# A change to a kernel

A Trainium2 kernel in Tile. Each change is traced through the code before it is run; then its result is given, and at the end why.

## The inputs

From the reference program:

~~~python
D_MODEL = 1024
BATCH = 1
SEQ = 256
DEPTH = 4
N_MEM = 256
HEAD_DIM = 64
N_MIX_HEADS = 12
MIX_WIDTH = N_MIX_HEADS * HEAD_DIM
N_MEM_HEADS = 4
MEM_WIDTH = N_MEM_HEADS * HEAD_DIM
D_FF = 2816
CHUNK = 128
BLOCK_Q = 128
ROPE_THETA = 10000.0
DILATED_GROUPS = ((128, 1), (512, 4), (2048, 16))
HEADS_PER_DIL_GROUP = N_MIX_HEADS // len(DILATED_GROUPS)
DIL_OUT_WIDTH = HEADS_PER_DIL_GROUP * HEAD_DIM
RMS_EPS = 1e-6
LN_EPS = 1e-5
NEG_INF = -1e30
ATTN_SCALE = HEAD_DIM ** -0.5
MAX_POS_OFFSET = 1024
N_NORMS = 6
N_A = (DEPTH + 2) // 3
N_B = (DEPTH + 1) // 3
N_C = DEPTH // 3
A_IN = 2 * MIX_WIDTH + MEM_WIDTH
A_OUT = MIX_WIDTH + MEM_WIDTH
B_IN = 3 * MIX_WIDTH + MEM_WIDTH
B_OUT = DIL_OUT_WIDTH + MEM_WIDTH
C_IN = 3 * MIX_WIDTH + N_MIX_HEADS + MEM_WIDTH
C_OUT = MIX_WIDTH + MEM_WIDTH
kernel_name = 'hybrid_interleaved_gmlp_dilated_fox_macaron'
_drawn_inputs = setup_inputs
def setup_inputs(seed: int = 0) -> dict:
    key = jax.random.key(seed)
    ks = jax.random.split(key, 20)
    f32 = jnp.float32
    def dense(k, shape, fan_in):
        return jax.random.normal(k, shape, f32) * fan_in ** -0.5
    def gain(k, shape):
        return 1.0 + 0.02 * jax.random.normal(k, shape, f32)
    x = jax.random.normal(ks[0], (BATCH, SEQ, D_MODEL), f32)
    mem = jax.random.normal(ks[1], (BATCH, N_MEM, D_MODEL), f32)
    offset = jax.random.randint(ks[2], (BATCH, 1), 0, MAX_POS_OFFSET, dtype=jnp.int32)
    positions = (offset + jnp.arange(SEQ, dtype=jnp.int32)[None, :]).astype(jnp.int32)
    return {
        'x': x,
        'mem': mem,
        'positions': positions,
        'norm_g': gain(ks[3], (DEPTH, N_NORMS, D_MODEL)),
        'mem_norm_g': gain(ks[4], (DEPTH, D_MODEL)),
        'w_mem_kv': dense(ks[5], (DEPTH, D_MODEL, 2 * MEM_WIDTH), D_MODEL),
        'ffn_w_gate_up': dense(ks[6], (DEPTH, 2, D_MODEL, 2 * D_FF), D_MODEL),
        'ffn_w_down': dense(ks[7], (DEPTH, 2, D_FF, D_MODEL), D_FF),
        'a_w_in': dense(ks[8], (N_A, D_MODEL, A_IN), D_MODEL),
        'a_spatial_w': dense(ks[9], (N_A, N_MIX_HEADS, CHUNK, CHUNK), CHUNK),
        'a_spatial_b': gain(ks[10], (N_A, N_MIX_HEADS, CHUNK)),
        'a_v_norm_g': gain(ks[11], (N_A, MIX_WIDTH)),
        'a_w_out': dense(ks[12], (N_A, A_OUT, D_MODEL), A_OUT),
        'b_w_in': dense(ks[13], (N_B, D_MODEL, B_IN), D_MODEL),
        'b_w_out': dense(ks[14], (N_B, B_OUT, D_MODEL), B_OUT),
        'c_w_in': dense(ks[15], (N_C, D_MODEL, C_IN), D_MODEL),
        'c_forget_bias': jax.random.uniform(ks[16], (N_C, N_MIX_HEADS), f32, 1.0, 5.0),
        'c_w_out': dense(ks[17], (N_C, C_OUT, D_MODEL), C_OUT),
    }
def setup_inputs(seed=0):
    import zlib
    import numpy as np
    out = dict(_drawn_inputs(seed))
    spreads = {}
    factors = {'mem_norm_g': 7.029, 'a_spatial_b': 3.575, 'a_v_norm_g': 5.807}
    for name, (base, spread) in spreads.items():
        noise = np.random.default_rng([zlib.crc32(name.encode()), seed]).standard_normal(out[name].shape)
        drawn = base * np.exp(spread * noise) if base else spread * noise
        out[name] = __import__('jax').numpy.asarray(drawn.astype(out[name].dtype))
    for name, factor in factors.items():
        out[name] = (out[name] * factor).astype(out[name].dtype)
    return out
~~~

## The kernel

This version passes the check below. Parts that the changes do not touch are left out, as marked.

~~~python
from collections import deque
from contextlib import ExitStack
import numpy as np
import concourse.bass as bass
import concourse.tile as tile
from concourse import mybir
from concourse._compat import with_exitstack
F32 = mybir.dt.float32
F32R = mybir.dt.float32r
I32 = mybir.dt.int32
BF16 = mybir.dt.bfloat16
AF = mybir.ActivationFunctionType
ALU = mybir.AluOpType
AX = mybir.AxisListType
P = 128
SEQ = 256
D = 1024
KD = D // P
DFF = 2816
NF = DFF // P
DEPTH = 4
NH = 12
HD = 64
MIX = NH * HD
MEMW = 256
EPS = 1e-6
# ... lines 27 to 32 left out
def pairs(*cols):
    return tuple((c, c + P) for c in cols)
MIX_GROUPS = {
    0: [((768, 1280),), ((1280, 1536),)],
    1: [pairs(0, 256, 512, 768), pairs(1024, 1280, 128, 384), ((1536, 2048),), ((2048, 2304),),
        pairs(640, 896, 1152, 1408)],
    2: [((1536, 2048),), ((2048, 2316),)],
}
# ... lines 41 to 47 stand in the diff
    order = [("g0", l, f, i) for i in range(4)] + [("u0", l, f, i) for i in range(4)]
    nd = 0
    for j in range(GRP, NF):
        order += [("G", l, f, j), ("U", l, f, j)]
        if j >= 7 and nd < NF - HELD:
            order.append(("D", l, f, nd))
            nd += 1
    while nd < NF:
        order.append(("D", l, f, nd))
        nd += 1
    return order
def group_units(width):
    per = 1024 // width
    k = 0
    while k < KD:
        n = min(per, KD - k)
        yield k, n
        k += n
def group_width(rng):
    return sum(b - a for a, b in rng)
# ... lines 68 to 94 left out
def pack_weights(i):
    w_in = {0: i["a_w_in"][0], 1: i["b_w_in"][0], 2: i["c_w_in"][0], 3: i["a_w_in"][1]}
    w_out = {0: i["a_w_out"][0], 1: i["b_w_out"][0], 2: i["c_w_out"][0], 3: i["a_w_out"][1]}
    def rows(w, k, n):
# ... lines 99 to 107 left out
        elif c in ("G", "U"):
# ... lines 109 to 128 left out
def constants():
# ... lines 130 to 132 left out
    tri1 = np.concatenate([(s <= t), np.ones((P, P), bool)], axis=1).astype(np.float32)
# ... lines 134 to 143 left out
class Trunk:
    def __init__(self, ctx, tc, io):
        self.ctx, self.tc, self.nc, self.io = ctx, tc, tc.nc, io
# ... lines 147 to 149 left out
        self.main = pool("main")
        self.small = pool("small", 4)
        self.ps = pool("ps", space=bass.MemoryType.PSUM)
# ... lines 153 to 163 left out
        self.bg = deque()
    def rot(self, *shape):
        t = self.ps.tile([P, 512], F32, tag="rot", name="rot", bufs=4)
        return t
    def acc(self):
        return self.ps.tile([P, 1024], F32, tag="acc", name="acc", bufs=2)
# ... lines 170 to 187 left out
    def pump(self, lag=1, most=2):
        while most and self.split_n < len(self.plan) and self.split_n < self.released + RING - lag:
            self.split_next()
            most -= 1
    def split(self, hi, lo, src):
        self.nc.scalar.activation(out=hi, in_=src, func=AF.Copy)
        self.nc.vector.tensor_tensor(out=lo, in0=src, in1=hi.bitcast(F32), op=ALU.subtract)
    def take(self, *key):
        assert self.plan[self.taken] == key, (self.plan[self.taken], key)
        while not self.ready:
            self.split_next()
        a, b = unit_shape(key)
        self.taken += 1
        return tuple(t[:, :a * b].rearrange("p (a b) -> p a b", a=a) for t in self.ready.popleft())
    def slot(self, free=0):
        self.released += free
        if self.bg:
            self.bg.popleft()()
        self.pump()
# ... lines 207 to 214 left out
    def rows_chunk(self, out, x, k, t, w, kk, start, stop):
        lh = tuple(v[:, k, t * P:(t + 1) * P] for v in x)
        self.mm3(out, lh, tuple(v[:, kk, :] for v in w), start, stop)
    def cols_unit(self, out, x, w):
        for k in range(KD):
            self.mm3(out, tuple(v[:, k, :] for v in w), tuple(v[:, k, :] for v in x), k == 0, k == KD - 1)
    def rsqrt(self, out, ss, eps_tile):
        g = self.nc.gpsimd
        g.tensor_tensor(out=out, in0=ss, in1=eps_tile, op=ALU.add)
        g.tensor_tensor(out=out, in0=out, in1=self.neghalf, op=ALU.pow)
    def gain(self, l, n, tag):
        t = self.main.tile([P, D], F32, tag=tag, name=tag)
        self.nc.sync.dma_start(out=t, in_=self.io["norm_g"][l, n].partition_broadcast(P))
        return t
    def ln_stages(self, st, t, ps, post_scale, post_eps, gpost, gpre):
# ... lines 230 to 232 left out
        junk = lambda: self.main.tile([P, D], BF16, tag="junk", name="junk")
        ss = self.small.tile([P, 1], F32, tag="ss", name="ss")
# ... lines 235 to 238 left out
        def rows():
            if st["rows"] is None:
                st["rows"] = self.main.tile([P, 2, D], F32, tag="rows", name="rows")
# ... lines 242 to 259 left out
    def transpose_rows(self, rows, xt, t, n=KD):
        nc = self.nc
        for k0 in range(0, n, 4):
            ps = self.rot()
            for k in range(k0, k0 + 4):
                nc.tensor.transpose(ps[:, (k - k0) * P:(k - k0 + 1) * P], rows[:, k * P:(k + 1) * P], self.ident)
            src = ps.rearrange("p (k t) -> p k t", k=4)
            self.split(xt[0][:, k0:k0 + 4, t * P:(t + 1) * P], xt[1][:, k0:k0 + 4, t * P:(t + 1) * P], src)
    def new_xt(self, a="xth", b="xtl"):
        return tuple(self.main.tile([P, KD, SEQ], F32R, tag=n, name=n) for n in (a, b))
    def boundary(self, ys, post, pre):
        st = {}
        gpost = None if post is None else post[0]
        scale, eps = (None, None) if post is None else post[1:]
# ... lines 274 to 287 stand in the diff
        self.x = [c.tile([P, D], F32, name=f"x{t}") for t in range(2)]
        self.ident = c.tile([P, P], F32, name="ident")
        nc.sync.dma_start(out=self.x[0], in_=io["x"][:P, :])
        self.gpre = self.gain(0, 0, "gpre")
        nc.sync.dma_start(out=self.ident, in_=io["ident"])
        self.load_next()
        nc.sync.dma_start(out=self.x[1], in_=io["x"][P:, :])
        for _ in range(RAW - 1):
            self.load_next()
        self.neghalf = c.tile([P, 1], F32, name="neghalf")
        self.eps1 = c.tile([P, 1], F32, name="eps1")
        self.eps16 = c.tile([P, 1], F32, name="eps16")
        nc.gpsimd.memset(self.neghalf, -0.5)
# ... lines 301 to 308 stand in the diff
        self.tri1 = c.tile([P, SEQ], F32, name="tri1")
        self.mg = c.tile([P, DEPTH * KD], F32, name="mg")
        self.R = c.tile([P, SEQ], F32, name="R")
        self.r_mem = c.tile([P, 2], F32, name="r_mem")
        def loads():
            nc.sync.dma_start(out=self.tri1, in_=io["tri1"])
            nc.sync.dma_start(out=self.mg, in_=io["mem_g"])
        def squares():
            ps = [self.rot() for _ in range(2)]
            for k in range(KD):
                m = self.mem_chunk(k)
                sq = fp.tile([P, SEQ], F32, tag="memf", name="memf", bufs=2)
                nc.scalar.activation(out=sq, in_=m, func=AF.Square, scale=1 / 32)
                for t in range(2):
                    nc.tensor.matmul(ps[t][:, 0:2], sq[:, t * P:(t + 1) * P], self.tri1[:, P:P + 2], start=(k == 0),
                                     stop=(k == KD - 1))
            for t in range(2):
                nc.vector.tensor_scalar(out=self.r_mem[:, t:t + 1], in0=ps[t][:, 0:1], scalar1=EPS, scalar2=None,
                                        op0=ALU.add)
            nc.gpsimd.tensor_tensor(out=self.r_mem, in0=self.r_mem, in1=self.neghalf.to_broadcast([P, 2]), op=ALU.pow)
        def inverse():
            ps = self.rot()
            for t in range(2):
                d = fp.tile([P, SEQ], F32, tag="memf", name="memf", bufs=2)
                nc.vector.tensor_scalar(out=d[:, :P], in0=self.ident, scalar1=self.r_mem[:, t:t + 1], scalar2=None,
                                        op0=ALU.mult)
                nc.tensor.matmul(ps[:, t * P:(t + 1) * P], self.tri1[:, P:2 * P], d[:, :P], start=True, stop=True)
            nc.vector.tensor_copy(out=self.R, in_=ps[:, :SEQ])
        return [loads, squares, inverse]
    def rope_tables(self, fp):
        nc, io, c = self.nc, self.io, self.const
        self.cos = c.tile([P, 2, HD], F32, name="cos")
        self.sin = c.tile([P, 2, HD], F32, name="sin")
        H = HD // 2
        pi = fp.tile([P, 2], I32, name="pi")
        pf = fp.tile([P, 2], F32, name="pf")
        inv = fp.tile([P, H], F32, name="inv")
        a, b, kt = (fp.tile([P, 2, H], F32, name=n) for n in ("ra0", "rb0", "rk0"))
# ... lines 347 to 379 left out
    def ffn(self, l, f, post_next, pre_next, last=False):
        nc, tc = self.nc, self.tc
        with tc.tile_pool(name=f"ffn{l}{f}", bufs=1, reuse_waits="tile") as fp:
# ... lines 383 to 386 left out
            def group0(t):
# ... lines 388 to 396 left out
                nc.vector.scalar_tensor_tensor(out=T, in0=T, scalar=1.0, in1=g, op0=ALU.add, op1=ALU.mult)
                u = self.rot()
                if t == 0:
                    held.extend(self.take("u0", l, f, i) for i in range(4))
                for i in range(4):
                    for kk in range(2):
                        k = 2 * i + kk
                        self.rows_chunk(u, xt, k, t, held[4 + i], kk, k == 0, k == 7)
                    self.slot(t)
                nc.vector.tensor_tensor(out=T, in0=T, in1=u, op=ALU.mult)
# ... lines 407 to 413 stand in the diff
                self.bg.extend(self.setup2(fp) + self.rope_tables(fp))
            gpost = self.gain(l, post_next[0], "gpost")
            gpre = self.gain(*pre_next, "gpre") if pre_next else None
            if f == 0:
                self.bg.extend(self.mem_gained(l))
            hs = {}
            ys = [None, None]
            def hT(j, t):
                if j < GRP:
                    return tuple(h[:, j, t * P:(t + 1) * P] for h in h0)
                return tuple(h[:, t * P:(t + 1) * P] for h in hs[j])
# ... lines 425 to 433 left out
            for j in range(GRP, NF):
# ... lines 435 to 445 left out
                if j == GRP:
                    group0_t(1)
                    ys = [self.acc() for _ in range(2)]
                if j >= 7 and nd < NF - HELD:
                    w = self.take("D", l, f, nd)
                    for t in range(2):
                        down(nd, t, w)
                    nd += 1
                    self.slot(1)
            held = [self.take("D", l, f, j) for j in range(nd, NF)]
            for j in range(nd, NF):
                down(j, 0, held[j - nd])
# ... lines 458 to 463 stand in the diff
            turn(1)
        if last:
            for t in range(2):
                nc.sync.dma_start(out=self.io["out"][t * P:(t + 1) * P, :], in_=self.x[t])
    def mem_chunk(self, k):
        m = self.main.tile([P, SEQ], F32, tag="memraw", name="memraw", bufs=2)
        self.nc.sync.dma_start(out=m, in_=self.io["mem_t"][k * P:(k + 1) * P, :])
        return m
# ... lines 472 to 481 left out
    def mem_kv(self, l):
        nc = self.nc
        km = self.main.tile([P, 2, SEQ], F32, tag="km", name="km")
        vm = self.main.tile([P, 2, SEQ], F32, tag="vm", name="vm")
        ps = self.rot().rearrange("p (a b) -> p a b", a=2)
# ... lines 487 to 490 left out
        ps = self.rot().rearrange("p (a b) -> p a b", a=2)
# ... lines 492 to 503 left out
    def rows_pass(self, held, t, xt):
        n, units = held
        ps = self.rot()
        for k, m, w in units:
            for kk in range(m):
                self.rows_chunk(ps[:, :n], xt, k + kk, t, w, kk, k + kk == 0, k + kk == KD - 1)
            self.slot(t)
        return ps
    def in_rows(self, l, g, xt):
        n = group_width(MIX_GROUPS[l % 3][g])
        ps = [self.rot() for _ in range(2)]
        for k, m in group_units(n):
            w = self.take("R", l, g, k, m)
            for t in range(2):
                for kk in range(m):
# ... lines 519 to 530 stand in the diff
        self.nc.scalar.activation(out=qm, in_=ps, func=AF.Copy, scale=-0.125)
        return qm
    def weigh(self, p, mn, den):
        nc = self.nc
        nc.scalar.activation(out=p, in_=p, func=AF.Exp, scale=-1.0, bias=mn, accum_out=den)
        rd = self.small.tile([P, 1], F32, tag="rd", name="rd")
        nc.vector.reciprocal(out=rd, in_=den)
        nc.vector.tensor_scalar(out=p, in0=p, scalar1=rd, scalar2=None, op0=ALU.mult)
# ... lines 539 to 550 left out
    def pair_steps(self, mp, blk, q, k, v, i, vcol, yt, soft, o, tiles, last):
        nc = self.nc
        def step(t):
# ... lines 554 to 576 left out
    def mem_steps(self, mp, qm, km, vm, yt, blk):
        nc = self.nc
        ops = {}
        def soft(p, sp, i, t, w):
            mn = self.small.tile([P, 2], F32, tag="mn", name="mn")
            nc.vector.tensor_reduce(out=mn, in_=sp[:, :, :SEQ], axis=AX.X, op=ALU.min)
            den = self.small.tile([P, 2], F32, tag="md", name="md")
            rd = self.small.tile([P, 2], F32, tag="mrd", name="mrd")
            for e in range(2):
                nc.scalar.activation(out=p[:, e, :], in_=sp[:, e, :SEQ], func=AF.Exp, scale=-1.0, bias=mn[:, e:e + 1],
                                     accum_out=den[:, e:e + 1])
            nc.vector.reciprocal(out=rd, in_=den)
            for e in range(2):
                nc.vector.tensor_scalar(out=p[:, e, :], in0=p[:, e, :], scalar1=rd[:, e:e + 1], scalar2=None, op0=ALU.mult)
        def o(i, t):
            if i == 0:
                ops[t] = self.rot()[:, :2 * P].rearrange("p (a b) -> p a b", a=2)
            return ops[t][:, i, :]
        def last(i, t):
            if i == 1:
# ... lines 597 to 617 stand in the diff
        w = o["w"][j]
        a = tuple(v[:, j, t * P:(t + 1) * P] for v in o["yt"])
        for x, y in ((a[0], w[0]), (a[0], w[1]), (a[1], w[0])):
            for h in range(2):
                self.nc.tensor.matmul(o["y"][t][:, h * 512:(h + 1) * 512], x, y[:, 0, h * 512:(h + 1) * 512],
# ... lines 623 to 635 stand in the diff
        with self.tc.tile_pool(name=f"mix{l}", bufs=1, reuse_waits="tile") as mp:
            getattr(self, "mix_" + kind)(mp, l, j, self.xt)
    def gains(self, l):
        return self.gain(l, 3, "gpost"), self.gain(l, 4, "gpre")
    def mix_a(self, mp, l, j, xt):
        nc, io = self.nc, self.io
        sw = mp.tile([P, NH, P], F32, name="sw")
        nc.sync.dma_start(out=sw, in_=io["sw"][j])
        bt = mp.tile([P, 6, P], F32, name="bt")
        for e in range(2):
            nc.sync.dma_start(out=bt[e * HD:(e + 1) * HD], in_=io["sb"][j, e].partition_broadcast(HD))
        vg = mp.tile([P, MIX], F32, name="vg")
        nc.sync.dma_start(out=vg, in_=io["vg"][j].partition_broadcast(P))
        vr = mp.tile([P, 2, MIX], F32, name="vr")
        ut = mp.tile([P, 6, SEQ], F32, name="ut")
        def gelu(ps, n, dst):
            z = mp.tile([P, 512], F32, tag="z2", name="z2", bufs=2)[:, :n]
            nc.scalar.activation(out=z, in_=ps, func=AF.Square)
            nc.vector.tensor_scalar(out=z, in0=z, scalar1=0.044715, scalar2=1.0, op0=ALU.mult, op1=ALU.add)
            nc.vector.tensor_tensor(out=z, in0=z, in1=ps, op=ALU.mult)
            nc.scalar.activation(out=z, in_=z, func=AF.Tanh, scale=float(np.sqrt(2 / np.pi)))
            nc.vector.scalar_tensor_tensor(out=dst, in0=z, scalar=1.0, in1=ps, op0=ALU.add, op1=ALU.mult)
        def norm(t):
            bs = self.small.tile([P, 3, 6], F32, tag="bs", name="bs", bufs=2)
            for i in range(3):
                nc.vector.bn_stats(out=bs[:, i, :], in_=vr[:, t, i * 256:(i + 1) * 256])
            mv = self.small.tile([P, 2], F32, tag="mv", name="mv", bufs=2)
            nc.vector.bn_aggr(out=mv, in_=bs)
            r = self.small.tile([P, 1], F32, tag="vr", name="vr_", bufs=2)
            nc.vector.tensor_scalar(out=r, in0=mv[:, 1:2], scalar1=4.0, scalar2=16 * LN_EPS, op0=ALU.mult, op1=ALU.add)
            nc.gpsimd.tensor_tensor(out=r, in0=r, in1=self.neghalf, op=ALU.pow)
            nc.vector.scalar_tensor_tensor(out=vr[:, t, :], in0=vr[:, t, :], scalar=mv[:, 0:1], in1=vg,
                                           op0=ALU.subtract, op1=ALU.mult)
            nc.vector.tensor_scalar(out=vr[:, t, :], in0=vr[:, t, :], scalar1=r, scalar2=None, op0=ALU.mult)
        held = [self.take_rows(l, 0)]
        first = [self.rows_pass(held[0], 0, xt)]
# ... lines 672 to 678 stand in the diff
        a = self.rows_pass(held[0], 1, xt)
        b = self.rows_pass(held[1], 1, xt)
        gelu(a, 512, vr[:, 1, 0:512])
        gelu(b[:, :256], 256, vr[:, 1, 512:768])
        qm = self.q_mem(l, 0, xt)
        nc.vector.tensor_tensor(out=sw, in0=sw, in1=self.tri1[:, :P].unsqueeze(1).to_broadcast([P, NH, P]), op=ALU.mult)
        nc.vector.tensor_scalar(out=bt, in0=bt, scalar1=0.5, scalar2=None, op0=ALU.mult)
# ... lines 686 to 693 stand in the diff
            for pr in range(2):
                for c in range(2):
                    for e in range(2):
                        h = 4 * i + 2 * pr + e
                        nc.tensor.matmul(m[e * HD:(e + 1) * HD, pr, c, :], vr[:, c, h * HD:(h + 1) * HD], sw[:, h, :],
                                         start=True, stop=True)
            g = mp.tile([P, 2, 2, P], F32, tag="z2", name="g", bufs=2)
            nc.vector.tensor_tensor(out=g, in0=m, in1=bt[:, 2 * i:2 * i + 2, :].unsqueeze(2).to_broadcast([P, 2, 2, P]),
                                    op=ALU.add)
            gf = g.rearrange("p h c d -> p (h c d)")
# ... lines 704 to 718 stand in the diff
        nc.sync.dma_start(out=mask, in_=self.io["mask_b"])
        qk = mp.tile([P, 12, SEQ], F32, name="qk")
        vr = mp.tile([P, 2, MIX], F32, name="vr")
        H = HD // 2
        def rope(ps, t):
            a = mp.tile([P, 512], F32, tag="p", name="ra", bufs=4)
            b = mp.tile([P, 512], F32, tag="p", name="rb", bufs=4)
            p3, a3, b3 = (v.rearrange("p (h d) -> p h d", d=HD) for v in (ps, a, b))
            nc.vector.tensor_tensor(out=a3, in0=p3, in1=self.cos[:, t, :].unsqueeze(1).to_broadcast([P, 8, HD]), op=ALU.mult)
            for lo, hi in ((0, H), (H, HD)):
                nc.vector.tensor_tensor(out=b3[:, :, lo:hi], in0=p3[:, :, H - lo:HD - lo],
                                        in1=self.sin[:, t, lo:hi].unsqueeze(1).to_broadcast([P, 8, H]), op=ALU.mult)
            nc.vector.tensor_tensor(out=a, in0=a, in1=b, op=ALU.add)
            return a
        def turn(c0, nq, a, t):
            ps = self.rot().rearrange("p (k c) -> p k c", k=4)
            for k in range(4):
                nc.tensor.transpose(ps[:, k, :], a[:, k * P:(k + 1) * P], self.ident)
            for c, d, f in ((0, nq, -0.125), (nq, 4, 1.0)):
                if d > c:
                    nc.scalar.activation(out=qk[:, c0 + c:c0 + d, t * P:(t + 1) * P], in_=ps[:, c:d, :], func=AF.Copy,
                                         scale=f)
        def turn1(a, t):
            ps = self.rot().rearrange("p (k c) -> p k c", k=4)
            for k in range(4):
                nc.tensor.transpose(ps[:, k, :], a[:, k * P:(k + 1) * P], self.ident)
            for c, d, f in ((0, 2, 1.0), (2, 4, -0.125)):
                nc.scalar.activation(out=qk[:, 4 + c:4 + d, t * P:(t + 1) * P], in_=ps[:, c:d, :], func=AF.Copy, scale=f)
        h0 = self.take_rows(l, 0)
        r0 = rope(self.rows_pass(h0, 0, xt), 0)
# ... lines 749 to 755 stand in the diff
        r0 = rope(self.rows_pass(h0, 1, xt), 1)
        r1 = rope(self.rows_pass(h1, 1, xt), 1)
        ps = self.in_rows(l, 2, xt)
        turn(0, 3, r0, 1)
# ... lines 760 to 769 stand in the diff
            w = nk * P
            c0 = 0 if sp == 0 else 6
            def qi(g):
                return (0, 1, 2, 6, 7, 8)[3 * sp + g]
# ... lines 774 to 789 left out
            def T():
                s["pt"] = []
                for e in range(2):
                    pt = mp.tile([P, 6, P], F32, tag="pt", name="bpt", bufs=2)
                    self.turn_probs([s["p"][e][:, g, b * P:(b + 1) * P] for g in range(3) for b in range(nk)], pt)
                    s["pt"].append(pt)
            def V():
                o = self.rot()[:, :P]
                for b in range(3 * nk):
                    for e in range(2):
                        c = (4 * (b // nk) + 2 * sp + e) * HD
                        nc.tensor.matmul(o[e * HD:(e + 1) * HD], vr[:, b % nk, c:c + HD], s["pt"][e][:, b, :],
# ... lines 802 to 823 stand in the diff
        nc.sync.dma_start(out=mask, in_=self.io["mask_c"])
        fb = mp.tile([P, NH], F32, name="fb")
        nc.sync.dma_start(out=fb, in_=self.io["fbias"][j].partition_broadcast(P))
        qT = mp.tile([P, 6, SEQ], F32, name="qT")
        kT = mp.tile([P, 6, SEQ], F32, name="kT")
        vr = mp.tile([P, 2, MIX], F32, name="vr")
        lf = mp.tile([P, 2, NH], F32, name="lf")
        ta = mp.tile([P, 2, NH], F32, name="ta")
        ct = mp.tile([NH, SEQ], F32, name="ct")
        cr = mp.tile([P, 2, NH], F32, name="cr")
        cb = mp.tile([P, NH, SEQ], F32, name="cb")
        def evac(ps, t):
            nc.scalar.activation(out=vr[:, t, 0:512], in_=ps[0], func=AF.Copy)
            nc.vector.tensor_tensor(out=lf[:, t, :], in0=ps[1][:, 256:268], in1=fb, op=ALU.add)
            nc.scalar.activation(out=vr[:, t, 512:768], in_=ps[1][:, 0:256], func=AF.Copy)
        h0 = self.take_rows(l, 0)
        a = self.rows_pass(h0, 0, xt)
# ... lines 841 to 847 stand in the diff
        nc.scalar.activation(out=ta, in_=lf, func=AF.Abs)
        nc.scalar.activation(out=ta, in_=ta, func=AF.Exp, scale=-1.0)
        nc.scalar.activation(out=ta, in_=ta, func=AF.Ln, bias=1.0)
        nc.vector.scalar_tensor_tensor(out=lf, in0=lf, scalar=0.0, in1=ta, op0=ALU.min, op1=ALU.subtract)
        def sums():
            tri, ones = self.tri1[:, :P], self.tri1[:, P:]
            a = self.rot()
            nc.tensor.matmul(a[:NH, :SEQ], lf[:, 0, :], self.tri1, start=True, stop=False)
            nc.tensor.matmul(a[:NH, P:SEQ], lf[:, 1, :], tri, start=False, stop=True)
            nc.scalar.activation(out=ct, in_=a[:NH, :SEQ], func=AF.Copy)
            b = self.rot()
            nc.tensor.matmul(b[:, 0:NH], tri, lf[:, 0, :], start=True, stop=True)
            nc.tensor.matmul(b[:, NH:2 * NH], ones, lf[:, 0, :], start=True, stop=False)
            nc.tensor.matmul(b[:, NH:2 * NH], tri, lf[:, 1, :], start=False, stop=True)
            nc.vector.tensor_copy(out=cr, in_=b[:, :2 * NH].rearrange("p (t h) -> p t h", t=2))
# ... lines 863 to 876 stand in the diff
            for e in range(2):
                h = 2 * i + e
                pe = p[:, e, :w]
                mn = self.small.tile([P, 1], F32, tag="bmn", name="cmn")
                den = self.small.tile([P, 1], F32, tag="bden", name="cden")
                nc.vector.scalar_tensor_tensor(out=pe, in0=sp[:, e, :w], scalar=cr[:, t, h:h + 1], in1=cb[:, h, :w],
                                               op0=ALU.subtract, op1=ALU.add)
                nc.vector.tensor_tensor_reduce(out=pe, in0=pe, in1=mask[:, SEQ - w:], scale=1.0, scalar=3e38,
                                               op0=ALU.add, op1=ALU.min, accum_out=mn)
                self.weigh(pe, mn, den)
        def out(i, t):
            if t == 0:
# ... lines 889 to 909 stand in the diff
        for l in range(DEPTH):
            self.ffn(l, 0, (1,), (l, 2))
            self.mixer(l, nj[l % 3])
            nj[l % 3] += 1
            last = l == DEPTH - 1
            self.ffn(l, 1, (5,), None if last else (l + 1, 0), last)
@with_exitstack
def trunk_kernel(ctx: ExitStack, tc: tile.TileContext, io):
    Trunk(ctx, tc, io).run()
def kernel(**inputs):
    import concourse.bacc as bacc
    from concourse.bass_utils import run_bass_kernel_spmd
    i = {k: np.asarray(v) for k, v in inputs.items()}
    host = {
        "x": i["x"][0],
        "pos": i["positions"].reshape(2, P).T,
        "norm_g": i["norm_g"],
        "mem_t": i["mem"][0].T,
        "mem_g": i["mem_norm_g"].reshape(DEPTH * KD, P).T,
        "sw": i["a_spatial_w"].transpose(0, 3, 1, 2),
        "sb": i["a_spatial_b"].reshape(2, 6, 2, P).transpose(0, 2, 1, 3),
        "vg": i["a_v_norm_g"],
        "fbias": i["c_forget_bias"],
# ... lines 933 to 936 left out
    arrays, io = {}, {}
    for name, a in host.items():
        a = np.ascontiguousarray(a)
        arrays[f"in_{name}"] = a
        io[name] = nc.dram_tensor(f"in_{name}", a.shape, mybir.dt.from_np(a.dtype), kind="ExternalInput").ap()
    io["out"] = nc.dram_tensor("out_x", (SEQ, D), F32, kind="ExternalOutput").ap()
# ... lines 943 to 946 left out
~~~

## The check

Each version is built for the chip and then run in the instruction-level simulator with its race detector on. The run must end, and the outputs must be finite and agree with the reference within bounds. A version can fail by a data race, a semaphore race, a deadlock, NaN or inf, wrong values, a read of memory that it has not written, or a refusal by the build. The simulator fills memory that was never written with NaN and refuses most reads of bytes that still belong to an earlier tile. Tile gives a tile its slot at its first write; tiles of one tag take their slots in the order in which the code first writes them, while other ready work may be reordered; a deadlock over slots is found when the kernel is built.

## Change 1, to the kernel above

~~~diff
--- before.py
+++ after.py
@@ -41,7 +41,7 @@
 MIX_COLS = {
     0: [1536, 1664] + [P * i for i in range(6)],
     1: [2304, 2432],
-    2: [P * i + MIX * j for i in range(6) for j in range(2)] + [2316, 2444],
+    2: [2316, 2444] + [P * i + MIX * j for i in range(6) for j in range(2)],
 }
 N_OUT = {0: 8, 1: 4, 2: 8}
 def ffn_chunks(l, f):
@@ -274,14 +274,11 @@
         def turn(t):
             for stage in self.ln_stages(st, t, None if ys is None else ys[t], scale, eps, gpost, pre):
                 stage()
-            if pre is not None:
-                if t == 0:
-                    self.xt = self.new_xt()
-                go = lambda: self.transpose_rows(st["rows"][:, t, :], self.xt, t)
-                if t == 0:
-                    go()
-                else:
-                    self.second = go
+        def trans(t):
+            if t == 0:
+                self.xt = self.new_xt()
+            self.transpose_rows(st["rows"][:, t, :], self.xt, t)
+        self.trans = trans
         return turn
     def setup(self):
         nc, io, c = self.nc, self.io, self.const
@@ -301,8 +298,9 @@
         nc.gpsimd.memset(self.eps1, EPS)
         nc.gpsimd.memset(self.eps16, 16 * EPS)
         turn = self.boundary(None, None, self.gpre)
-        for t in range(2):
-            turn(t)
+        turn(0)
+        self.trans(0)
+        turn(1)
         self.pump(most=RING)
     def setup2(self, fp):
         nc, io, c = self.nc, self.io, self.const
@@ -407,7 +405,7 @@
             def group0_t(t):
                 self.transpose_rows(hrow[t], h0, t, GRP)
             group0(0)
-            self.second()
+            self.trans(1)
             group0(1)
             group0_t(0)
             if (l, f) == (0, 0):
@@ -458,6 +456,8 @@
                 self.slot()
             turn = self.boundary(ys, (gpost, 1 / 16, self.eps16), gpre)
             turn(0)
+            if not last:
+                self.trans(0)
             for j in range(nd, NF):
                 down(j, 1, held[j - nd])
                 self.slot(1)
@@ -519,12 +519,21 @@
                     self.rows_chunk(ps[t][:, :n], xt, k + kk, t, w, kk, k + kk == 0, k + kk == KD - 1)
             self.slot(1)
         return ps
+    def cols_halves(self, l, c, xt, done):
+        s = {}
+        def half(i):
+            if i == 0:
+                s["ps"] = self.rot().rearrange("p (a b) -> p a b", a=2)
+            self.cols_unit(s["ps"][:, i, :], xt, self.take("C", l, c + i))
+            self.slot(1)
+            if i == 1:
+                done(s["ps"])
+        return [lambda: half(0), lambda: half(1)]
     def in_cols(self, l, c, xt):
-        ps = self.rot().rearrange("p (a b) -> p a b", a=2)
-        for i in range(2):
-            self.cols_unit(ps[:, i, :], xt, self.take("C", l, c + i))
-            self.slot(1)
-        return ps
+        got = []
+        for f in self.cols_halves(l, c, xt, got.append):
+            f()
+        return got[0]
     def q_mem(self, l, c0, xt):
         qm = self.main.tile([P, 2, SEQ], F32, tag="qm", name="qm")
         ps = self.in_cols(l, c0, xt)
@@ -597,21 +606,25 @@
                 self.split(yt[0][:, blk:blk + 2, t * P:(t + 1) * P], yt[1][:, blk:blk + 2, t * P:(t + 1) * P], ops[t])
         a, b = (self.pair_steps(mp, blk, qm, km, vm, i, 0, yt, soft, o, lambda t: 2, last) for i in range(2))
         return [a[0], b[0]], [a[1], b[1]]
-    def weave(self, steps, fill, ahead=1):
-        n = len(steps)
-        for i in range(min(ahead, n)):
-            steps[i][0]()
-        for i in range(n):
-            if i + ahead < n:
-                steps[i + ahead][0]()
-            for f in fill.get(i, ()):
-                f()
-            steps[i][1]()
-            steps[i][2]()
-            self.pump()
-    def out_first(self, l, n, yt):
+    def weave(self, seq):
+        for x in seq:
+            if isinstance(x, tuple):
+                step, part = x
+                if part == "s":
+                    step[0]()
+                else:
+                    step[1]()
+                    step[2]()
+                    self.pump()
+            else:
+                x()
+    def out_first(self, l, n, yt, post, pre):
         o = {"w": [], "y": [self.acc()], "n": n, "yt": yt}
-        return o, [lambda j=j: self.out_step(l, o, 0, j) for j in range(n)]
+        for j in range(n):
+            self.out_step(l, o, 0, j)
+        o["turn"] = self.boundary(o["y"], (post, 1 / 32, self.eps1), pre)
+        o["turn"](0)
+        return o
     def out_step(self, l, o, t, j):
         if t == 0:
             o["w"].append(self.take("O", l, j))
@@ -623,13 +636,12 @@
                                       start=(j == 0 and x is a[0] and y is w[0]),
                                       stop=(j == o["n"] - 1 and x is a[1]))
         self.slot(t)
-    def out_rest(self, l, o, post, pre):
+    def out_rest(self, l, o):
         o["y"].append(self.acc())
-        turn = self.boundary(o["y"], (post, 1 / 32, self.eps1), pre)
-        turn(0)
+        self.trans(0)
         for j in range(o["n"]):
             self.out_step(l, o, 1, j)
-        turn(1)
+        o["turn"](1)
     def mixer(self, l, j):
         kind = "abc"[l % 3]
         self.pbufs = (3, 4, 3)[l % 3]
@@ -672,7 +684,7 @@
         held.append(self.take_rows(l, 1))
         first.append(self.rows_pass(held[1], 0, xt))
         km, vm = self.mem_kv(l)
-        self.second()
+        self.trans(1)
         gpost, gpre = self.gains(l)
         gelu(first[0], 512, vr[:, 0, 0:512])
         gelu(first[1][:, :256], 256, vr[:, 0, 512:768])
@@ -686,8 +698,7 @@
         for t in range(2):
             norm(t)
         yt = self.new_xt("mgh", "mgl")
-        def gate(i):
-            ps = self.in_cols(l, 2 + 2 * i, xt)
+        def gate(i, ps):
             gelu(ps.rearrange("p a b -> p (a b)"), 512, ut[:, 2 * i:2 * i + 2, :].rearrange("p a b -> p (a b)"))
         def mixing(i):
             m = self.rot().rearrange("p (h c d) -> p h c d", h=2, c=2)
@@ -704,15 +715,15 @@
             nc.vector.tensor_tensor(out=gf, in0=gf, in1=ut[:, 2 * i:2 * i + 2, :].rearrange("p a b -> p (a b)"), op=ALU.mult)
             self.split(*(v[:, 2 * i:2 * i + 2, :].rearrange("p a b -> p (a b)") for v in yt), gf)
         m0, m1 = self.mem_steps(mp, qm, km, vm, yt, 6)
-        o = {}
-        def start_out():
-            o["o"], todo = self.out_first(l, 8, yt)
-            for f in todo:
-                f()
-        self.weave(m0 + m1, {0: [lambda: gate(0)], 1: [lambda: gate(1), lambda: mixing(0)],
-                             2: [lambda: gate(2), lambda: mixing(1)], 3: [lambda: mixing(2)]})
-        start_out()
-        self.out_rest(l, o["o"], gpost, gpre)
+        u = [self.cols_halves(l, 2 + 2 * i, xt, lambda ps, i=i: gate(i, ps)) for i in range(3)]
+        self.weave([
+            (m0[0], "s"), u[0][0], (m0[1], "s"), u[0][1], (m0[0], "v"), u[1][0], (m0[1], "v"), u[1][1],
+            lambda: mixing(0), (m1[0], "s"), u[2][0], lambda: mixing(1), (m1[1], "s"), u[2][1], (m1[0], "v"),
+            lambda: mixing(2),
+        ])
+        o = self.out_first(l, 8, yt, gpost, gpre)
+        self.weave([(m1[1], "v")])
+        self.out_rest(l, o)
     def mix_b(self, mp, l, j, xt):
         nc = self.nc
         mask = mp.tile([P, 3, SEQ], F32, name="mb")
@@ -749,7 +760,7 @@
         h1 = self.take_rows(l, 1)
         r1 = rope(self.rows_pass(h1, 0, xt), 0)
         km, vm = self.mem_kv(l)
-        self.second()
+        self.trans(1)
         gpost, gpre = self.gains(l)
         turn(0, 3, r0, 0)
         turn1(r1, 0)
@@ -760,10 +771,11 @@
         turn1(r1, 1)
         for t in range(2):
             nc.scalar.activation(out=vr[:, t, 0:512], in_=ps[t], func=AF.Copy)
-        ps = self.in_rows(l, 3, xt)
-        for t in range(2):
-            nc.scalar.activation(out=vr[:, t, 512:768], in_=ps[t][:, 0:256], func=AF.Copy)
         yt = self.new_xt("mgh", "mgl")
+        def v_rest():
+            ps = self.in_rows(l, 3, xt)
+            for t in range(2):
+                nc.scalar.activation(out=vr[:, t, 512:768], in_=ps[t][:, 0:256], func=AF.Copy)
         def step(sp, t):
             s = {}
             nk = t + 1
@@ -802,22 +814,31 @@
                                          start=(b == 0), stop=(b == 3 * nk - 1))
                 self.split(*(v[:, sp, t * P:(t + 1) * P] for v in yt), o)
             return S, T, V
-        st = {}
-        def last_group():
-            ps = self.in_rows(l, 4, xt)
-            st["r"] = [rope(ps[t], t) for t in range(2)]
-        def turn_last():
-            for t in range(2):
-                turn(8, 1, st["r"][t], t)
-        last_group()
+        s00, s01, s10, s11 = (step(a, t) for a in range(2) for t in range(2))
+        ps = []
+        n, units = group_width(MIX_GROUPS[1][4]), list(group_units(group_width(MIX_GROUPS[1][4])))
+        def last_group(a, b):
+            if a == 0:
+                ps.extend(self.rot() for _ in range(2))
+            for k, m in units[a:b]:
+                w = self.take("R", l, 4, k, m)
+                for t in range(2):
+                    for kk in range(m):
+                        self.rows_chunk(ps[t][:, :n], xt, k + kk, t, w, kk, k + kk == 0, k + kk == KD - 1)
+                self.slot(1)
+        self.weave([
+            (s00, "s"), v_rest, lambda: last_group(0, 1), (s01, "s"), (s00, "v"), lambda: last_group(1, 3), (s01, "v"),
+            lambda: last_group(3, 4),
+        ])
+        r = [rope(ps[t], t) for t in range(2)]
         qm = self.q_mem(l, 0, xt)
-        turn_last()
+        for t in range(2):
+            turn(8, 1, r[t], t)
         m0, m1 = self.mem_steps(mp, qm, km, vm, yt, 2)
-        self.weave([step(0, 0), step(0, 1), step(1, 0)] + m0 + [step(1, 1)] + m1, {})
-        o, todo = self.out_first(l, 4, yt)
-        for f in todo:
-            f()
-        self.out_rest(l, o, gpost, gpre)
+        self.weave([(s10, "s"), (m0[0], "s"), (s10, "v"), (m0[1], "s"), (m0[0], "v"), (s11, "s"), (m0[1], "v")])
+        o = self.out_first(l, 4, yt, gpost, gpre)
+        self.weave([(m1[0], "s"), (s11, "v"), (m1[1], "s"), (m1[0], "v"), (m1[1], "v")])
+        self.out_rest(l, o)
     def mix_c(self, mp, l, j, xt):
         nc = self.nc
         mask = mp.tile([P, SEQ], F32, name="mc")
@@ -841,7 +862,7 @@
         h1 = self.take_rows(l, 1)
         evac((a, self.rows_pass(h1, 0, xt)), 0)
         km, vm = self.mem_kv(l)
-        self.second()
+        self.trans(1)
         gpost, gpre = self.gains(l)
         a = self.rows_pass(h0, 1, xt)
         evac((a, self.rows_pass(h1, 1, xt)), 1)
@@ -863,14 +884,10 @@
             d = self.dram.tile([NH, SEQ], F32, name="cd")
             nc.gpsimd.dma_start(out=d, in_=ct)
             nc.gpsimd.dma_start(out=cb, in_=d.rearrange("h s -> (h s)").partition_broadcast(P).rearrange("p (h s) -> p h s", h=NH))
-        def qk(i):
-            ps = self.in_cols(l, 2 * i, xt)
+        def qk(i, ps):
             nc.scalar.activation(out=qT[:, i, :], in_=ps[:, 0, :], func=AF.Copy, scale=-0.125)
             nc.scalar.activation(out=kT[:, i, :], in_=ps[:, 1, :], func=AF.Copy)
-        qk(0)
-        sums()
-        qk(1)
-        qk(2)
+        qm = self.q_mem(l, 0, xt)
         yt = self.new_xt("mgh", "mgl")
         ops = {}
         def soft(p, sp, i, t, w):
@@ -889,21 +906,24 @@
                 ops[i] = self.rot()[:, :SEQ]
             return ops[i][:, t * P:(t + 1) * P]
         def last(i, t):
-            if t == 1:
+            if i >= 4:
+                self.split(*(v[:, i, t * P:(t + 1) * P] for v in yt), ops[i][:, t * P:(t + 1) * P])
+            elif t == 1:
                 self.split(yt[0][:, i, :], yt[1][:, i, :], ops[i])
-        steps = []
-        for i in range(6):
-            steps += self.pair_steps(mp, 0, qT, kT, vr, i, 0, yt, soft, out, lambda t: t + 1, last)
-        q = {}
-        def get_q():
-            q["q"] = self.q_mem(l, 12, xt)
-        self.weave(steps[:11], {1: [lambda: qk(3)], 3: [lambda: qk(4)], 5: [lambda: qk(5)], 7: [get_q]})
-        m0, m1 = self.mem_steps(mp, q["q"], km, vm, yt, 6)
-        self.weave(steps[11:] + m0 + m1, {})
-        o, todo = self.out_first(l, 8, yt)
-        for f in todo:
-            f()
-        self.out_rest(l, o, gpost, gpre)
+        m0, m1 = self.mem_steps(mp, qm, km, vm, yt, 6)
+        a = [self.pair_steps(mp, 0, qT, kT, vr, i, 0, yt, soft, out, lambda t: t + 1, last) for i in range(6)]
+        f = [self.cols_halves(l, 2 + 2 * i, xt, lambda ps, i=i: qk(i, ps)) for i in range(6)]
+        self.weave([
+            (m0[0], "s"), f[0][0], (m0[1], "s"), sums, f[0][1], (m0[0], "v"), (m1[0], "s"), f[1][0], (m0[1], "v"),
+            (m1[1], "s"), f[1][1], (m1[0], "v"), f[2][0], (m1[1], "v"), f[2][1],
+            (a[0][0], "s"), (a[0][1], "s"), f[3][0], (a[0][0], "v"), (a[1][0], "s"), f[3][1], (a[0][1], "v"),
+            (a[1][1], "s"), f[4][0], (a[1][0], "v"), (a[2][0], "s"), f[4][1], (a[1][1], "v"),
+            (a[2][1], "s"), f[5][0], (a[2][0], "v"), (a[3][0], "s"), f[5][1], (a[2][1], "v"), (a[4][0], "s"),
+            (a[3][0], "v"), (a[5][0], "s"), (a[4][0], "v"), (a[3][1], "s"), (a[5][0], "v"),
+        ])
+        o = self.out_first(l, 8, yt, gpost, gpre)
+        self.weave([(a[4][1], "s"), (a[3][1], "v"), (a[5][1], "s"), (a[4][1], "v"), (a[5][1], "v")])
+        self.out_rest(l, o)
     def run(self):
         nj = {0: 0, 1: 0, 2: 0}
         self.setup()
~~~

### Trace

1. The diff, hunk by hunk.
- `MIX_COLS[2]`: memory-query columns 2316, 2444 move to indices 0, 1; q/k pairs to 2..13.
- `boundary`, `setup`, `ffn`: transposes leave `turn`; `self.trans(t)` is called explicitly; tags `rows`, `xth`, `xtl`, `rot`.
- `cols_halves`: `in_cols` cut into two closures, one `rot` tile across both.
- `weave`: takes an explicit list; "s" is `step[0]`, "v" is `step[1]`, `step[2]`.
- `out_first`: now issues all `out_step(l, o, 0, j)` and `turn(0)`; `out_rest` calls `trans(0)`; tags `acc`, `mgh`, `mgl`.
- `mix_a`: gates interleaved; `(m1[1], "v")` moves after `out_first`.
- `mix_b`: `v_rest`, `last_group` split in three; `(s11, "v")` and all `m1` move after `out_first`.
- `mix_c`: `q_mem(l, 0, xt)` first; `last` splits per token tile for i >= 4; five entries after `out_first`.

2. Column indices. In `mix_c`, `q_mem(l, 0, xt)` takes c = 0, 1 (2316, 2444); `f[i]` takes 2+2i, 3+2i, which hold `P*i` and `P*i + MIX`: q then k, as `qk` expects. Does the order of `take` still match the plan? Layer 0: R0, R1, mem_kv, C0, C1, C2..C7, O, unchanged. Layer 1: R3 (`v_rest`), R4, C0, C1, O, unchanged. Layer 2: C index runs 0..13 ascending as before, then O. `units` has 1024 // 512 = 2 rows each, 4 units, and `0:1`, `1:3`, `3:4` cover all four. The `assert` in `take` holds.

3. Transposes. `setup` issues `turn(0)`, `trans(0)`, `turn(1)`, and `ffn` issues `trans(1)` where `second()` stood. `if not last` matches the old `pre is not None`, since `pre_next` is None only when `last`. In mixers, `trans(0)` in `out_rest` allocates a new `xth`/`xtl`, after all `cols_unit` and `rows_chunk` reads of the old `xt`. `self.trans` is replaced at each `boundary`, and the previous `trans(1)` has been called earlier in the same phase. Every `xt` half is written once before use.

4. Are the t = 0 columns of `yt` written before `out_first`? `out_step` reads `v[:, j, t * P:(t + 1) * P]` with t = 0 for j in 0..n-1.
- `mix_a`, n = 8: blocks 0..5 from `mixing(0..2)`, full width. Blocks 6, 7 come from `last(i, t)` with `i == 1`, t = 0. `mem_steps` returns `[a[0], b[0]], [a[1], b[1]]`, so that is `(m0[1], "v")`, inside the first weave.
- `mix_b`, n = 4: `s00, s01, s10, s11` are (sp, t) = (0,0), (0,1), (1,0), (1,1). Block 0 from `(s00, "v")`, block 1 from `(s10, "v")`, blocks 2, 3 from `(m0[1], "v")`; all precede `out_first`.
- `mix_c`, n = 8: blocks 0, 1, 2 are split whole at `(a[i][1], "v")`; 4, 5 per tile at `(a[4][0], "v")`, `(a[5][0], "v")`; 6, 7 at `(m0[1], "v")`. Block 3 remains.

5. Block 3 of `mix_c`. At `(a[3][0], "v")` the call is `last(3, 0)`: `i >= 4` is false and `t == 1` is false, so nothing is written. The only write is `self.split(yt[0][:, i, :], yt[1][:, i, :], ops[i])` at `last(3, 1)`, that is `(a[3][1], "v")`. The first weave holds only `(a[3][1], "s")`, the scores. `(a[3][1], "v")` is the second entry of the weave after `o = self.out_first(l, 8, yt, gpost, gpre)`. So `out_step(2, o, 0, 3)` reads `yt[*][:, 3, 0:128]` before any write to it in program order. The call to `last` lies in left-out lines of `pair_steps`; as `mix_c` passes no `yt` write except `last`, and `V` produces the value, "s" cannot supply it. Dependencies follow program order, so the later split is ordered after the read and there is no race. `yt = self.new_xt("mgh", "mgl")` has one slot per tag in `main`, already assigned by the first split, and block 3 still holds what layer 1's `yt` tile wrote there (`blk:blk + 2` with blk = 2). This is a read of an earlier tile's bytes, on every schedule.

6. Producers in layer 0. `mixing(0)` follows `u[0][1]`, `mixing(1)` follows `u[1][1]`, `mixing(2)` follows `u[2][1]`; each `ut` pair is written by `gate` first.

7. Producers in layer 1. `qi` for sp = 0 is 0, 1, 2, and keys 3, 4, 5 come from `turn(0, 3, ...)` and `turn1`, both earlier; `s10`, `s11` need index 6 onward and follow `turn(8, 1, r[t], t)`. `V` reads `vr` up to column (8+2+1)*64+64 = 768, and `v_rest` precedes `(s00, "v")`.

8. Can the four `rot` slots deadlock before layer 2's read? In layer 1, `last_group(0, 1)` holds 2 slots until `rope`. Two remain for `(s00, "v")`, `(s01, "v")`: `turn_probs` tiles and `o`, each released by ScalarE/VectorE readers that precede the next allocation. `o` is split within `V`. In the memory steps `ops[t]` lives from i = 0 "v" to i = 1 "v", plus one open half-unit tile: two long-lived, two cycling. In `mix_c`, at `(a[5][0], "v")`, `ops[3]`, `ops[4]`, `ops[5]` are all live until the second weave, leaving one slot. Transpose tiles cycle through it if each step holds one at a time; those lines of `pair_steps` and `turn_probs` are left out. `out_first` uses `acc`, and `trans(0)` comes after the second weave. No cycle follows from the printed lines.

9. Tag `p` in `mix_b`, 4 buffers: `(s10, "s")` and `(s11, "s")` index `s["p"][e]` for two e. Live peak: s10 two plus m0[0] one; later s11 two plus m1[0] one, then m1[0] and m1[1]. The four `rope` tiles for `r` are allocated after `(s01, "v")`. In `mix_c` (3 buffers) at most two "s" results await their "v" before a third is issued. Counts fit.

10. PSUM groups. `ops[i]` halves for t = 0 and t = 1 share a bank; the Trainium skill, "PSUM — Partial Sum Buffer", states that `first_mm` clears bits and not data, so the finished t = 0 half survives. The two `ps` groups of `last_group` keep their own banks across the gaps. `acc`: `o["y"][0]` and `o["y"][1]` are allocated after the FFN's `ys` are read by `turn`.

11. Weighing. Layers 0 and 1 find every operand written. A `rot` deadlock in `mix_c` depends on left-out lines and is not shown. The read of `yt` block 3, columns 0:128, in `out_first` of layer 2 is certain on every schedule, and the simulator refuses most reads of bytes that still belong to an earlier tile, a matmul's among them. The forecast is a failure by that read.

Verdict before the run: it reads memory that it has not written, or goes out of bounds (chance of passing: 3 in 100).

### Result

The version read memory that it had not written, or went out of bounds.

~~~text
RuntimeError: Attempt to read data for sbuf tensor mgh_12209 (id: 1853) accessed memory that's potentially conflicting with
  - mgh_10105 (line 269, id: 1546)
~~~

## Trying a fix

Step 5 found it: `mgh_12209` is layer 2's `yt[0]`, whose block 3 `out_first` reads before `last(3, 1)` writes it; `mgh_10105`, from line 269, is the tile that `mem_gained(2)` takes. `last(3, 0)` must write its half, so the per-tile threshold in `last` has to start at 3.

~~~diff
--- before.py
+++ after.py
@@ -907,5 +907,5 @@
             return ops[i][:, t * P:(t + 1) * P]
         def last(i, t):
-            if i >= 4:
+            if i >= 3:
                 self.split(*(v[:, i, t * P:(t + 1) * P] for v in yt), ops[i][:, t * P:(t + 1) * P])
             elif t == 1:
~~~

Block 3's first 128 columns are now split at `(a[3][0], "v")`, before `out_first`; the rest at `(a[3][1], "v")`, before `out_rest`. Blocks 4 and 5 already work this way. `ops[3]` is allocated and last used where it was, and the failing version already built, so no slot deadlock is expected. Other blocks, and layers 0, 1 and 3, have their writes in time. Remaining risk: a fault in layer 2's tail or layer 3, which the refused read hid. Chance of passing: 90 in 100.

The patched version passed the check.

The run confirms the patch as handed in; the patched version was not run on a chip. It cures the fault. It gives up no part of the reordering, only the single whole-block split of block 3.

## Why change 1 failed

Tile's dependencies follow program order, so a read placed before the write that should feed it does not wait for that write, and the run shows the simulator refusing such bytes. In the kernel before the change every step finished before `out_first`, so the whole-block split at `t == 1` came first.

The code settles the chip case (not run): the output projection of token tile 0 would multiply stale values in place of block 3.

The trace in hindsight. Step 5 decided it, and its account of `last(3, 0)` and `(a[3][1], "v")` holds. Its claim that block 3 still holds the bytes of layer 1's `yt` is wrong: `mem_gained(l)` runs between the two mixers in left-out lines and uses the same tag.

Step 5 rested on left-out lines of `pair_steps` for the call to `last`; the message and the passing run agree with that reading. Step 8 left open a `rot` deadlock with `ops[3]`, `ops[4]`, `ops[5]` live, three of four slots; the failing version built and reached the simulator, and the patched version passed, so there is no slot deadlock. Step 9 took the `p` counts from left-out lines (the three buffers of `mix_c` stand in `self.pbufs = (3, 4, 3)[l % 3]`); the build settles that too. Its peak for `mix_b` is too low on its own count: `(s01, "s")` comes before `(s00, "v")`, so four tiles are live, which still fits four buffers. Step 7 took the key indices of `step` from left-out lines. The trace named no second fault, and the patched version showed none.

To carry over. When a reordering moves a consumer of one token tile ahead of some producer steps, list every block it reads and test each conditional write, such as `if i >= 4`, against the new order.
